# A change to a kernel

A Trainium2 kernel in Tile. Each change is traced through the code before it is run; then its result is given, and at the end why.

## The inputs

From the reference program:

~~~python
D_MODEL = 1024
BATCH = 1
SEQ = 256
DEPTH = 1
CONV_A_WIDTH = 512
CONV_A_K = 3
DN_HEADS = 8
DN_DK = 128
DN_DV = 128
DN_CONV_K = 5
CHUNK = 64
DN_QK = DN_HEADS * DN_DK
DN_VW = DN_HEADS * DN_DV
N_BRANCH = 2
D_FF = 2816
N_MOD = 9
EPS = 1e-6
SPLIT_SIZES = (
    CONV_A_WIDTH,
    CONV_A_WIDTH,
    CONV_A_WIDTH,
    2 * DN_QK + DN_VW,
    DN_VW,
    4 * DN_HEADS,
    N_BRANCH * D_MODEL,
)
IN_COLS = sum(SPLIT_SIZES)
SPLIT_OFFSETS = tuple(int(v) for v in np.cumsum(SPLIT_SIZES)[:-1])
DEPTH_2 = 2
N_MIXERS = 2
N_ATTN_LAYERS = (DEPTH_2 + 1) // 2
N_MLSTM_LAYERS = DEPTH_2 // 2
DA_HEADS = 8
DA_HEAD_DIM = 64
DA_V_DIM = 2 * DA_HEAD_DIM
DA_PROJ = 3 * DA_HEADS * 2 * DA_HEAD_DIM
Q_BLOCK = 128
REL_BUCKETS = 32
REL_MAX_DIST = 128
ML_HEADS = 4
ML_V_DIM = D_MODEL // ML_HEADS
ML_QK_DIM = ML_V_DIM // 2
ML_CHUNK = 64
CONV_WIDTH = 4
ML_QK_WIDTH = 2 * ML_HEADS * ML_QK_DIM
ML_V_WIDTH = ML_HEADS * ML_V_DIM
D_FF_2 = 4 * D_MODEL
_drawn_inputs = setup_inputs
def setup_inputs(seed=0):
    out = dict(first_inputs(seed))
    for name, value in second_inputs(seed + 1).items():
        if name != "x":
            out[name + "_2"] = value
    return out
def setup_inputs(seed=0):
    import zlib
    import numpy as np
    out = dict(_drawn_inputs(seed))
    spreads = {}
    factors = {'norm_ffn1': 4.169,
     'dn_norm': 8.0,
     'norm_ffn2': 7.014,
     'attn_lambda_q1_2': 8.0,
     'mlstm_norm_2': 2.844,
     'mlstm_b_i_2': 64.0,
     'mlstm_conv_b_2': 33.446,
     'mlstm_head_norm_2': 3.848}
    for name, (base, spread) in spreads.items():
        noise = np.random.default_rng([zlib.crc32(name.encode()), seed]).standard_normal(out[name].shape)
        drawn = base * np.exp(spread * noise) if base else spread * noise
        out[name] = __import__('jax').numpy.asarray(drawn.astype(out[name].dtype))
    for name, factor in factors.items():
        out[name] = (out[name] * factor).astype(out[name].dtype)
    return out
~~~

## The kernel

This version passes the check below. Parts that the changes do not touch are left out, as marked.

~~~python
from collections import deque
from contextlib import ExitStack
import numpy as np
import concourse.bass as bass
import concourse.tile as tile
from concourse import mybir
from concourse._compat import with_exitstack
F32 = mybir.dt.float32
F32R = mybir.dt.float32r
I32 = mybir.dt.int32
AF = mybir.ActivationFunctionType
ALU = mybir.AluOpType
AX = mybir.AxisListType
PSUM = bass.MemoryType.PSUM
P = 128
D = 1024
S = 256
KT = D // P
EPS = 1e-6
DFF = 2816
# ... lines 21 to 27 stand in the diff
NRAW1 = 5
NSLOT1 = 4
NFIRST = 7
def _plan(stages):
    plan = []
    if "ffn1" not in stages:
        for v in range(9):
            plan += [("ada", "w_ada", "ada", (v, k)) for k in range(0, KT, 2)]
    def cols(name, c0, c1):
        plan.append(("w", name, "cols", (c0, c1)))
    def rows(name, k0, tag="w"):
        plan.append((tag, name, "rows", (k0,)))
    def ada(v):
        return [("ada", "w_ada", "ada", (v, k)) for k in range(0, KT, 2)]
    def ffn(nm, extra=()):
        extra = deque(extra)
        n0 = 0
        if nm == "ffn1":
            n0 = NFIRST
            for n in range(0, NFIRST - 3, 2):
                rows(f"w_{nm}_down", n)
        for n in range(n0, NFF):
            cols(f"w_{nm}_up", n * P, DFF + n * P)
            if n % 2 == 1 and n >= 3:
                rows(f"w_{nm}_down", n - 3)
            if extra and n >= 2:
                plan.append(extra.popleft())
        rows(f"w_{nm}_down", NFF - 2)
        assert not extra
    def mlp(l):
        for n in range(0, NFF2, 2):
            cols(f"mlp_w1_2[{l}]", n * P, (n + 1) * P)
            if n >= 2:
                rows(f"mlp_w2_2[{l}]", n - 2)
        rows(f"mlp_w2_2[{l}]", NFF2 - 2)
    if "ffn1" in stages:
        sc, sh = ([("adac", "w_ada", "adac", (v, j)) for j in range(KT // 2)] for v in (1, 0))
        a, b = ([("w", "w_ffn1_up", "kmaj", (2 * j, n0, n1)) for j in range(KT // 2)] for n0, n1 in FIRST)
        plan += [sc[0], sh[0], a[0]]
        for j in range(1, KT // 2):
            plan += [sc[j], b[j - 1], sh[j], a[j]]
        plan.append(b[-1])
        ffn("ffn1", ada(2) + ada(4) + ada(3))
    if "mixer" in stages:
        z0 = 4608
        for i in range(0, NLATE, 2):
            cols("w_in", z0 + i * P, z0 + (i + 1) * P)
        pend = deque(ada(5) + ada(7) + ada(6) if "ffn1" in stages else [])
        def spare():
            if pend:
                plan.append(pend.popleft())
        for hp in range(4):
            for r in (1, 0, 2):
                c0 = 1536 + r * 1024 + hp * 256
                cols("w_in", c0, c0 + P)
        for i in range(NLATE, 8, 2):
            cols("w_in", z0 + i * P, z0 + (i + 1) * P)
            spare()
        ca = [r * 512 + i * P for i in range(4) for r in range(3)]
        for i in range(0, 12, 2):
            cols("w_in", ca[i], ca[i + 1])
            if i % 4 == 0:
                spare()
        for i in (4, 6, 0, 2):
            c0 = 6688 + ((i + 4) % 8) * P
            cols("w_in", c0, c0 + P)
            spare()
            if i == 6:
                for n in range(0, 8, 4):
                    plan.append(("w", "w_a_out", "k4", (n * P,)))
        for i in range(0, 8, 2):
            c0 = 5664 + i * P
            cols("w_in", c0, c0 + P)
            spare()
        for i in range(0, 8, 2):
            cols("w_b_out", i * P, (i + 1) * P)
            if i >= 2:
                rows("w_out", i - 2)
        rows("w_out", 6)
    if "ffn2" in stages:
        ffn("ffn2", ada(8) if "ffn1" in stages else ())
    if "attn" in stages:
        for i in range(0, 8, 2):
            cols("attn_w_in_2", i * P, (i + 1) * P)
            cols("attn_w_in_2", D + i * P, D + (i + 1) * P)
            plan.append(("w", "attn_w_in_2", "wide", (2 * D + i * P,)))
        for i in range(0, 8, 2):
            rows("attn_w_out_2", i)
    if "mlp0" in stages:
        mlp(0)
    if "mlstm" in stages:
        for h in range(4):
            cols("mlstm_w_in_2", h * P, 512 + h * P)
            plan.append(("w", "mlstm_w_in_2", "wide", (D + 2 * h * P,)))
        for i in range(0, 8, 2):
            cols("mlstm_w_in_2", 2 * D + i * P, 2 * D + (i + 1) * P)
        for i in range(0, 8, 2):
            rows("mlstm_w_out_2", i)
    if "mlp1" in stages:
        mlp(1)
    return plan
def _chunk(w, how, at):
    if how == "cols":
        return np.concatenate(
            [w[:, c:c + P].reshape(KT, P, P).transpose(1, 0, 2).reshape(P, D) for c in at], 1)
    if how == "wide":
        return w[:, at[0]:at[0] + 2 * P].reshape(KT, P, 2 * P).transpose(1, 0, 2).reshape(P, 2 * D)
    if how == "k4":
        return w[:, at[0]:at[0] + 4 * P].reshape(4, P, 4, P).transpose(1, 2, 0, 3).reshape(P, 2 * D)
    if how == "rows":
        return w[at[0] * P:(at[0] + 2) * P].reshape(2, P, D).transpose(1, 0, 2).reshape(P, 2 * D)
    if how == "ada":
        v, k = at
        return w[k * P:(k + 2) * P, v * D:(v + 1) * D].reshape(2, P, D).transpose(1, 0, 2).reshape(P, 2 * D)
    if how == "kmaj":
        k, n0, n1 = at
        t = np.stack([w[k * P:(k + 2) * P, c + n * P:c + (n + 1) * P].reshape(2, P, P)
                      for n in range(n0, n1) for c in (0, DFF)], 2)
        t = t.transpose(1, 0, 2, 3).reshape(P, -1)
        return np.concatenate([t, np.zeros((P, 2 * D - t.shape[1]), t.dtype)], 1)
    if how == "adac":
        v, j = at
        c = v * D + j * S
        return w[:, c:c + S].reshape(KT, P, S).transpose(1, 0, 2).reshape(P, 2 * D)
    raise ValueError(how)
def _fm(v):
    v = np.asarray(v).reshape(-1)
    return np.ascontiguousarray(v.reshape(-1, P).T)
def _rep(v):
    v = np.asarray(v).reshape(1, -1)
    return np.broadcast_to(v, (P, v.shape[1]))
def _pad(v):
    v = np.asarray(v)
    out = np.zeros((P, v.shape[1]), v.dtype)
    out[:v.shape[0]] = v
    return out
def _vectors(i):
    out = {}
    out["b_ada"] = _fm(i["b_ada"])
    for n in ("norm_ffn1", "norm_mix", "norm_ffn2", "norm_final", "attn_norm_2", "mlstm_norm_2",
              "mlp_norm_2", "final_norm_2", "dn_norm", "attn_subln_2", "mlstm_conv_b_2",
              "mlstm_head_norm_2"):
        out[n] = _fm(i[n])
    for n in ("conv_a", "conv_dn", "mlstm_conv_w_2"):
        w = np.asarray(i[n])[0]
        out[n] = w.reshape(w.shape[0], -1, P).transpose(2, 1, 0).reshape(P, -1)
    out["a_log"] = np.concatenate([_rep(i["a_log_fwd"]), _rep(i["a_log_bwd"])], 1)
    out["dt_bias"] = np.concatenate([_rep(i["dt_bias_fwd"]), _rep(i["dt_bias_bwd"])], 1)
    out["lam"] = np.concatenate([_rep(i[f"attn_lambda_{n}_2"]) for n in ("q1", "q2", "k1", "k2")], 1)
    out["rel"] = _pad(np.asarray(i["rel_bias_2"]))
    out["rel"][32] = 1.0
    out["b_if"] = _pad(np.stack([np.asarray(i["mlstm_b_i_2"])[0], np.asarray(i["mlstm_b_f_2"])[0]], 1))
    return out
def _t5_bucket(dist):
    n = np.maximum(dist, 0).astype(np.int64)
    d = np.maximum(n, 1).astype(np.float32)
    large = 16 + (np.log(d / np.float32(16)) / np.float32(np.log(128 / 16)) * np.float32(16)).astype(np.int32)
    return np.where(n < 16, n, np.minimum(large, 31))
def _constants():
    f = np.float32
    out = {}
    r = np.arange(P)
# ... lines 190 to 211 left out
class Stream:
    NRAW, NSLOT, AHEAD = 3, 3, 2
# ... lines 214 to 226 left out
    def load(self, c):
        nc = self.k.nc
        while self.loaded <= min(c, len(self.plan) - 1):
            _, _, how, at = self.plan[self.loaded]
# ... lines 231 to 238 left out
    def prep(self):
# ... lines 240 to 249 left out
        if kind == "ada":
# ... lines 251 to 257 left out
            if kt == KT - 1:
                self.todo.append((self.used + 1, v, self.acc))
        else:
# ... lines 261 to 268 left out
            self.ready.append((hi, lo, (name, how, at, half)))
# ... lines 270 to 283 left out
    def reduce(self, now=False):
        while self.todo and (now or self.todo[0][0] < self.used):
            _, v, acc = self.todo.popleft()
# ... lines 287 to 290 left out
    def next(self, name, ahead=AHEAD):
        self.fill(ahead + 1)
        hi, lo, what = self.ready.popleft()
        assert what[0] == name, (what, name)
        self.used += 1
        self.reduce()
        return hi, lo
class Kern:
    def __init__(self, ctx, tc, arg, voff, coff, plan, stages):
# ... lines 300 to 307 left out
        self.st = Stream(self, plan)
# ... lines 309 to 330 left out
    def unit(self, name):
        w = self.st.next(name)
# ... lines 333 to 355 left out
    def later(self, n, fn):
        self.lag.append([n, fn])
    def flush(self, all=False):
        now, self.lag = self.lag, []
        for e in now:
            e[0] -= 1
            if e[0] > 0 and not all:
                self.lag.append(e)
            else:
                e[1]()
    def tick(self, n=1):
        for _ in range(n):
            for g in list(self.side):
                try:
                    next(g)
# ... lines 371 to 377 left out
    def rsqrt(self, out, x, n, sh=None):
# ... lines 379 to 383 left out
        for _ in range(3):
# ... lines 385 to 397 left out
    def ada_cols(self, npe, ps=None):
        nc = self.nc
        raw, (v, j) = self.st.take()
        raw = raw.rearrange("p (k c) -> p k c", k=KT)
        acc = self.first.tile([P, 2, S], F32, tag="acc", name="acc1", bufs=2)
        for k in range(npe):
            a, c = acc[:, k % 2], self.cact[:, k:k + 1]
            if k < 2:
                nc.vector.tensor_scalar(a, raw[:, k], c, None, op0=ALU.mult)
            else:
                nc.vector.scalar_tensor_tensor(a, raw[:, k], c, a, op0=ALU.mult, op1=ALU.add)
        if ps is None:
            ps = self.first_ps
        ps = ps[:, 4 * j + 2 * v:4 * j + 2 * v + 2]
        m = self.mods[:, v * KT + 2 * j:v * KT + 2 * j + 2]
        def products():
            for i in range(2):
                s = slice(i * P, (i + 1) * P)
                for k in range(npe, KT):
                    nc.tensor.matmul(ps[:, i:i + 1], lhsT=raw[:, k, s], rhs=self.cact[:, k:k + 1],
                                     start=i == 0 and k == npe, stop=False, skip_group_check=True)
        def sums():
            for i in range(2):
                for e in range(2):
                    nc.tensor.matmul(ps[:, i:i + 1], lhsT=acc[:, e, i * P:(i + 1) * P], rhs=self.ones,
                                     start=npe == KT and e == 0, stop=e == 1, skip_group_check=npe < KT)
        def out():
            nc.vector.tensor_tensor(m, ps, self.vec("b_ada", v * KT + 2 * j, 2), op=ALU.add)
        return products, sums, out
# ... lines 427 to 446 left out
    def first_products(self, done):
        name = "w_ffn1_up"
        st = self.st
        banks = [[self.acc2() for _ in range(4)], [self.up2() for _ in range(3)]]
        accs = [[b[:, i] for b in bs for i in range(2)] for bs in banks]
        def part(g, kt, mid=()):
            wh, wl = st.next(name, 0)
# ... lines 454 to 463 left out
        self.first_ada[0][2]()
        t = self.first_t(0)
        _, sums, out = self.first_ada[1]
        sums()
        st.fill(1)
        out()
        st.fill(2)
        self.first_x(t)()
        for j in range(KT // 2):
            more = j < KT // 2 - 1
            if more:
                products, sums, out = self.ada_cols(NDVE)
            st.fill(3)
            part(0, 2 * j)
            if more:
# ... lines 479 to 482 left out
                products, sums, out = self.ada_cols(NDVE)
            else:
                st.fill(5)
# ... lines 486 to 488 left out
            st.fill(2)
            part(1, 2 * j, (products, sums) if more else ())
            if more:
                st.fill(2)
                out()
                st.fill(3)
                self.first_x(t)()
            else:
                self.flush()
            part(1, 2 * j + 1)
    def mod(self, v):
        return self.mods[:, v * KT:(v + 1) * KT]
    def sq_start(self):
        self.ssum = self.work.tile([P, 2, S], F32, tag="ssum", name="ssum", bufs=1)
    def sq_add(self, j):
        nc = self.nc
        h = self.h[:, 2 * j:2 * j + 2]
        if j == 0:
            nc.scalar.activation(self.ssum, h, AF.Square)
            return
        sq = self.work.tile([P, 2, S], F32, tag="sq", name="sq", bufs=2)
        nc.scalar.activation(sq, h, AF.Square)
        nc.gpsimd.tensor_tensor(self.ssum, self.ssum, sq, op=ALU.add)
    def norm_sum(self):
        nc = self.nc
        if self.sqs is not None:
            return self.norm_sum2()
        ps = self.up()
        for b in range(2):
            for i in range(2):
                nc.tensor.matmul(ps[:, b:b + 1], lhsT=self.ssum[:, i, b * P:(b + 1) * P], rhs=self.ones,
                                 start=i == 0, stop=i == 1)
        m = self.small.tile([P, 2], F32, tag="nm", name="nm")
        nc.vector.tensor_scalar(m, ps[:, 0:2], 1.0 / D, EPS, op0=ALU.mult, op1=ALU.add)
        self.rtok = self.work.tile([P, 2], F32, tag="rtok", name="rtok")
        self.rsqrt(self.rtok, m, 2)
    def norm_sum2(self):
        nc = self.nc
        ps = self.up()
        for b in range(2):
            for k in range(KT):
                nc.tensor.matmul(ps[:, 2 * b:2 * b + 2], lhsT=self.sqs[k // 2][:, k % 2, b * P:(b + 1) * P],
                                 rhs=self.wsq[:, k], start=k == 0, stop=k == KT - 1)
        m = self.small.tile([P, 2, 2], F32, tag="nm2", name="nm2")
        r = self.work.tile([P, 2, 2], F32, tag="rtok2", name="rtok2", bufs=1)
        nc.vector.tensor_scalar(m, ps[:, 0:4].rearrange("p (b k) -> p k b", b=2), 1.0 / D, None, op0=ALU.mult)
        nc.vector.tensor_scalar(m[:, 0], m[:, 0], EPS, None, op0=ALU.add)
        nc.vector.scalar_tensor_tensor(m[:, 1], m[:, 0], EPS, m[:, 1], op0=ALU.mult, op1=ALU.add)
        self.rsqrt(r.rearrange("p a b -> p (a b)"), m.rearrange("p a b -> p (a b)"), 4)
        self.rtok1, self.rtok = r[:, 0], r[:, 1]
    def spread(self, ps, tok, c0=0):
        for b in range(2):
            self.nc.tensor.matmul(ps[:, c0 + b * P:c0 + (b + 1) * P],
                                  lhsT=tok[:, b:b + 1].to_broadcast([P, P]), rhs=self.const("ident"),
                                  start=True, stop=True)
    def norm_spread(self):
        ps = self.up()
        self.spread(ps, self.rtok)
        self.rs = self.work.tile([P, S], F32, tag="rs", name="rs", bufs=1)
        self.nc.scalar.copy(self.rs, ps)
        if self.sqs is not None:
            ps = self.up()
            self.spread(ps, self.rtok1)
            self.r1 = self.r1_tile
            self.nc.scalar.copy(self.r1, ps)
            self.sqs = None
    def new_x(self):
        self.xh = self.xpool.tile([P, KT, S], F32R, tag="xh", name="xh")
        self.xl = self.xpool.tile([P, KT, S], F32R, tag="xl", name="xl")
        return self.xh, self.xl
    def wide_x(self, es, s):
        p = self.xwp = es.enter_context(self.tc.tile_pool(name="xw", bufs=1, side="right"))
        x = [p.tile([P, KT, SX], F32R, name=n) for n in ("xwh", "xwl")]
        s = s.unsqueeze(2).to_broadcast([P, KT, 2])
        self.nc.scalar.copy(x[0][:, :, S:], s)
        self.nc.vector.tensor_sub(x[1][:, :, S:], s, x[0][:, :, S:].bitcast(F32))
        return x
    def x_late(self, j, a, x):
        nc = self.nc
        for k in (2 * j, 2 * j + 1):
            nc.scalar.mul(x[0][:, k, :S], self.h[:, k], a[:, k:k + 1])
        def low():
            for k in (2 * j, 2 * j + 1):
                nc.vector.scalar_tensor_tensor(x[1][:, k, :S], self.h[:, k], a[:, k:k + 1],
                                               x[0][:, k, :S].bitcast(F32), op0=ALU.mult, op1=ALU.subtract)
        self.later(1, low)
    def x_full(self, a, s):
        nc = self.nc
# ... lines 577 to 584 stand in the diff
                nc.vector.scalar_tensor_tensor(t[k], self.h[:, k], a[:, k:k + 1], self.rs,
                                               op0=ALU.mult, op1=ALU.mult)
            for k in ks:
                nc.scalar.activation(x[0][:, k], t[k], AF.Identity, bias=s[:, k:k + 1])
            def low(ks=ks, t=t):
                for k in ks:
                    nc.vector.scalar_tensor_tensor(x[1][:, k], t[k], s[:, k:k + 1], x[0][:, k].bitcast(F32),
                                                   op0=ALU.add, op1=ALU.subtract)
            self.later(1, low)
            yield
    def late_bias(self, ps):
        b = self.small.tile([P, 1], F32, tag="lbias", name="lbias", bufs=8)
        self.nc.vector.tensor_copy(b, ps[:, S:S + 1])
        return b
    def mod_gain(self, v, norm):
        a = self.small.tile([P, KT], F32, tag="gain", name="gain")
        self.nc.vector.scalar_tensor_tensor(a, self.mod(v), 1.0, self.vec(norm), op0=ALU.add, op1=ALU.mult)
        return a
    def late(self):
        self.held, self.groups = deque(), 0
    def group(self, fn):
        self.groups += 1
        self.held.append(fn)
        if self.groups == 1:
            self.norm_sum()
        elif self.groups == 2:
            self.norm_spread()
        if self.groups >= 2:
            while self.held:
                self.held.popleft()()
    def down_start(self):
        self.accs = [self.acc2() for _ in range(KT // 2)]
        self.acc = [self.accs[n // 2][:, n % 2] for n in range(KT)]
    def down(self, name, kts, first, last, xs, end=None):
        if not last:
            for i, (xh, xl) in enumerate(xs):
                wh, wl = self.unit(name)
                for n in range(KT):
                    s = slice(n * P, (n + 1) * P)
# ... lines 624 to 630 stand in the diff
            for i, (xh, xl) in enumerate(xs):
                self.mm3(self.acc[n], w[i][0][:, s], w[i][1][:, s], xh, xl, False, i == len(xs) - 1)
            if n % 2:
                end(n // 2)
        self.flush(True)
    def end_step(self, gate, late):
        nc = self.nc
        double = isinstance(late, tuple) and late[0] == "double"
        if double:
            _, late, x = late
            self.sqs = []
        elif late is not None:
            late, x = late
        if not double:
            self.sq_start()
        def end(j):
            ks = (2 * j, 2 * j + 1)
            if gate is None:
                nc.vector.tensor_tensor(self.h[:, 2 * j:2 * j + 2], self.accs[j], self.h[:, 2 * j:2 * j + 2],
                                        op=ALU.add)
            else:
                for k in ks:
                    nc.vector.scalar_tensor_tensor(self.h[:, k], self.acc[k], gate[:, k:k + 1], self.h[:, k],
                                                   op0=ALU.mult, op1=ALU.add)
            self.flush()
            if late is not None:
                self.x_late(j, late, x)
            if double:
                sq = self.sqp.tile([P, 2, S], F32, name="sqd")
                nc.scalar.activation(sq, self.h[:, 2 * j:2 * j + 2], AF.Square)
                self.sqs.append(sq)
            else:
                self.sq_add(j)
        return end
    def swiglu(self, nm, gate_v, late, wide=None, after_wide=None, first=None):
        nc = self.nc
        up, dn = f"w_{nm}_up", f"w_{nm}_down"
        g = {}
        with ExitStack() as es:
            fp = es.enter_context(self.tc.tile_pool(name=nm, bufs=2))
            if first is None:
                self.down_start()
            def product(n, a, b):
                gf = fp.tile([P, S], F32, tag="gf", name="gf", bufs=4)
                a(gf)
                b(gf)
                gh = fp.tile([P, S], F32R, tag="gh", name="gh", bufs=8 if first else 6)
                gl = fp.tile([P, S], F32R, tag="gl", name="gl", bufs=8 if first else 6)
                self.split(gf, gh, gl)
                g[n] = (gh, gl)
            def silu(ps):
                sa = fp.tile([P, S], F32, tag="sa", name="sa", bufs=3)
                nc.scalar.activation(sa, ps, AF.Silu)
                return sa
            def whole(n, sa, ps):
                product(n, lambda gf: None, lambda gf: nc.vector.tensor_tensor(gf, ps, sa, op=ALU.mult))
            n0 = 0
            if first is not None:
                n0 = NFIRST
                self.first_products(lambda n, a, b: whole(n, silu(a), b))
                first.close()
                self.down_start()
                for n in range(0, NFIRST - 3, 2):
                    self.down(dn, None, n == 0, False, [g.pop(n), g.pop(n + 1)])
            for n in range(n0, NFF):
                if wide is not None and 2 * n < NLATE:
                    pa = self.up(SX)
                    self.unit_cols(pa, up, wide)
                    sa = fp.tile([P, S], F32, tag="sa", name="sa", bufs=3)
                    def gate_a(pa=pa, sa=sa):
                        t = fp.tile([P, S], F32, tag="ta", name="ta", bufs=2)
                        nc.vector.tensor_tensor(t, pa[:, :S], self.rs, op=ALU.mult)
                        nc.scalar.activation(sa, t, AF.Silu, bias=self.late_bias(pa))
                    self.group(gate_a)
                    pb = self.up(SX)
                    self.unit_cols(pb, up, wide)
                    def gate_b(pb=pb, sa=sa, n=n):
                        def a(gf):
                            nc.vector.tensor_tensor(gf, pb[:, :S], self.rs, op=ALU.mult)
                        def b(gf):
                            nc.vector.scalar_tensor_tensor(gf, gf, self.late_bias(pb), sa, op0=ALU.add, op1=ALU.mult)
                        product(n, a, b)
                    if 2 * n + 2 == NLATE:
                        self.flush()
                    self.group(gate_b)
                    if 2 * n + 2 == NLATE:
# ... lines 717 to 758 left out
    def bias_job(self):
# ... lines 760 to 774 left out
        for _ in range(6):
# ... lines 776 to 793 left out
    def attn_core(self, hp, q, k, bank):
# ... lines 795 to 802 left out
        def logits(i):
            lgs = []
            for m in range(2):
# ... lines 806 to 809 left out
                lgs.append(lg)
# ... lines 811 to 878 left out
        for i in range(2):
# ... lines 880 to 884 left out
            self.ys.append((yh, yl))
    def attention(self, late):
        nc = self.nc
        x = (self.xh, self.xl)
        with ExitStack() as es:
# ... lines 890 to 896 left out
            for hp in range(4):
                qk = []
                for nm in "qk":
                    t = ap.tile([P, 2, S], F32, tag=nm, name=nm, bufs=2)
                    qk.append(t)
# ... lines 902 to 913 left out
                self.side.append(self.attn_core(hp, qk[0], qk[1], bank))
# ... lines 915 to 1049 left out
    def dn_inverse(self):
# ... lines 1051 to 1074 left out
        for _ in range(3):
# ... lines 1076 to 1090 left out
        for _ in range(3):
# ... lines 1092 to 1195 left out
    def dn_rest(self):
# ... lines 1197 to 1200 left out
        while live or h < 8:
            if h < 8 and len(live) < 4:
                live.append(self.dn_solve(h))
                h += 1
            for g in list(live):
                try:
                    next(g)
# ... lines 1208 to 1210 left out
    def mixer(self, wide, wide_es, late):
        nc = self.nc
        nm = "w_in"
        with ExitStack() as es:
# ... lines 1215 to 1223 left out
            self.side.append(self.x_full(self.gain_mix, self.mod(3)))
            for n in range(NLATE):
# ... lines 1226 to 1230 left out
                if n == NLATE - 1:
# ... lines 1232 to 1239 left out
            with self.tc.tile_pool(name="mix1", bufs=1) as m1:
# ... lines 1241 to 1267 left out
                for hp in range(4):
                    kqv = []
                    for r in (1, 0, 2):
                        t = m1.tile([P, 2, S], F32, tag=f"qkv{r}", name=f"qkv{r}", bufs=2)
                        kqv.append(t)
# ... lines 1273 to 1276 left out
                        if hp == 0 and r == 1:
# ... lines 1278 to 1281 left out
                            self.side.append(chain())
                    pairs.append(kqv)
                for n in range(NLATE, 8):
# ... lines 1285 to 1295 left out
            self.side.append(self.dn_rest())
# ... lines 1297 to 1471 left out
    def mlstm(self, late):
# ... lines 1473 to 1475 left out
        with ExitStack() as es:
# ... lines 1477 to 1514 left out
            for h in range(4):
# ... lines 1516 to 1520 left out
                if h == 0:
                    pg = self.up()
                    for k in range(KT):
                        self.mm3(pg[:64], wgh[:, k], wgl[:, k], x[0][:, k], x[1][:, k], k == 0, k == KT - 1)
                    self.group(lambda: self.side.append(self.ml_gates(pg)))
                pv = self.unit_wide(nm, x)
                def evac(pv=pv, h=h):
                    for b in range(2):
                        nc.scalar.mul(self.v[:, b, h * S:(h + 1) * S], pv[b], self.rtok[:, b:b + 1])
                self.group(evac)
                def core(h=h, qk=qk):
                    for _ in range(4 if h == 0 else 2):
                        yield
                    yield from self.ml_core(h, *qk)
                self.side.append(core())
            for n in range(8):
                ps = self.up()
                self.unit_cols(ps, nm, x)
                while n // 2 not in self.ym:
                    self.flush()
                    self.tick()
                gated(n, ps)
            nm = "mlstm_w_out_2"
            assert not self.side
            self.down_start()
            for i in range(3):
                self.down(nm, None, i == 0, False, [ys[2 * i], ys[2 * i + 1]])
            self.flush(True)
            self.down(nm, None, False, True, [ys[6], ys[7]], self.end_step(None, late()))
    def h_settle(self):
        if not self.unsettled:
            return
        self.unsettled = False
        for k in range(KT):
            self.nc.vector.scalar_tensor_tensor(self.h[:, k], self.h[:, k], self.vec("norm_final", k, 1), self.r1,
                                                op0=ALU.mult, op1=ALU.mult)
    def first_late(self, a, x):
        for j in range(KT // 2):
            self.x_late(j, a, x)
        self.flush(True)
    def run(self):
        nc, arg, st = self.nc, self.arg, self.stages
        self.xpool = self.pool("x", 1)
        self.dram = self.ctx.enter_context(self.tc.tile_pool(name="dram", bufs=1, space=bass.MemoryType.DRAM))
        self.vecs = self.keep.tile([P, arg["vecs"].shape[1]], F32, name="vecs")
        self.consts = self.keep.tile([P, arg["consts"].shape[1]], F32, name="consts")
        self.h = self.keep.tile([P, KT, S], F32, name="h")
        self.cact = self.keep.tile([P, KT], F32, name="cact")
        self.ones = self.keep.tile([P, 1], F32, name="ones")
        self.mods = self.keep.tile([P, 9 * KT], F32, name="mods")
        self.wsq = self.keep.tile([P, KT, 2], F32, name="wsq")
        self.r1_tile = self.keep.tile([P, S], F32, name="r1")
        self.unsettled = False
        self.sqs = None
        es0 = ExitStack()
        self.first = es0.enter_context(self.tc.tile_pool(name="first", bufs=1, side="right"))
        c = self.small.tile([P, KT], F32, tag="c", name="c")
        nc.sync.dma_start(c, arg["c"])
        self.st.load(2)
        nc.scalar.dma_start(self.h, arg["x"])
        nc.scalar.dma_start(self.vecs, arg["vecs"])
        nc.scalar.dma_start(self.consts[:, :P], arg["consts"][:, :P])
        nc.vector.memset(self.ones, 1.0)
        nc.scalar.activation(self.cact, c, AF.Silu)
        self.sq_start()
        if "ffn1" in st:
            sq = self.first.tile([P, 3, 2, S], F32, name="sq1")
            h = self.h.rearrange("p (j a) s -> p j a s", a=2)
            nc.scalar.activation(self.ssum, h[:, 0], AF.Square)
            nc.scalar.activation(sq[:, 0], h[:, 1], AF.Square)
            for j in (1, 2):
                nc.vector.tensor_tensor(sq[:, j], h[:, j + 1], h[:, j + 1], op=ALU.mult)
            for j in (1, 2, 0):
                nc.vector.tensor_tensor(self.ssum, self.ssum, sq[:, j], op=ALU.add)
            self.new_x()
            self.gain1 = self.first.tile([P, KT], F32, name="gain1")
            self.first_ps = self.up()
            self.first_ada = [self.ada_cols(6, self.acc2()[:, 0])]
            products, sums, _ = self.first_ada[0]
            products()
# ... lines 1601 to 1607 stand in the diff
                self.sq_add(j)
            self.st.start()
        nc.scalar.dma_start(self.consts[:, P:], arg["consts"][:, P:])
        w = self.vec("norm_final")
        nc.vector.tensor_copy(self.wsq[:, :, 0], self.ones.to_broadcast([P, KT]))
        nc.vector.tensor_tensor(self.wsq[:, :, 1], w, w, op=ALU.mult)
        if "ffn1" not in st:
            es0.close()
        wes = ExitStack()
        late = {}
        def wide(v, norm):
            def fn():
                self.gain_mix = self.keep.tile([P, KT], F32, name=f"gain{v}")
                nc.vector.scalar_tensor_tensor(self.gain_mix, self.mod(v + 1), 1.0, self.vec(norm),
                                               op0=ALU.add, op1=ALU.mult)
                self.xw = self.wide_x(wes, self.mod(v))
                return self.gain_mix, self.xw
            return fn
        def plain(g):
            def fn():
                return g, self.new_x()
            return fn
        def none():
            return None
        def double():
            self.unsettled = True
            self.sqp = self.fin.enter_context(self.tc.tile_pool(name="sqp", bufs=4, side="right"))
            a = self.keep.tile([P, KT], F32, name="gain_da")
            nc.vector.tensor_tensor(a, self.vec("norm_final"), self.vec("attn_norm_2"), op=ALU.mult)
            return "double", a, self.new_x()
        before = {"mixer": wide(3, "norm_mix"), "ffn2": wide(6, "norm_ffn2"), "attn": plain(self.vec("attn_norm_2")),
                  "mlp0": plain(self.vec("mlp_norm_2", 0, KT)), "mlstm": plain(self.vec("mlstm_norm_2")),
                  "mlp1": plain(self.vec("mlp_norm_2", KT, KT)), None: none}
        if st[0] != "ffn1":
            self.first_late(*before[st[0]]())
        self.fin = self.ctx.enter_context(ExitStack())
        for i, name in enumerate(st):
            nxt = st[i + 1] if i + 1 < len(st) else None
            late = before[nxt]
            if name == "ffn1":
                self.swiglu("ffn1", 2, late, first=es0)
            elif name == "mixer":
                self.mixer(self.xw, wes, late)
            elif name == "ffn2":
                self.late()
                self.side.append(self.x_full(self.gain_mix, self.mod(6)))
                def after_wide():
                    wes.close()
                    if nxt == "attn":
                        self.side.append(self.bias_job())
                self.swiglu("ffn2", 8, double if nxt == "attn" else late, self.xw, after_wide)
                if nxt is None:
                    self.norm_out("norm_final")
            elif name == "attn":
                if i == 0:
                    self.side.append(self.bias_job())
                    self.drain()
                self.attention(late)
            elif name == "mlstm":
                self.mlstm(late)
            else:
                self.mlp(int(name[-1]), late)
                if name == "mlp1":
                    self.norm_out("final_norm_2")
        if st[-1] not in ("ffn2", "mlp1"):
            nc.sync.dma_start(arg["out"], self.h)
    def norm_out(self, norm):
        nc = self.nc
        self.norm_sum()
        self.norm_spread()
        for j in range(KT // 2):
            for k in (2 * j, 2 * j + 1):
                nc.vector.scalar_tensor_tensor(self.h[:, k], self.h[:, k], self.vec(norm, k, 1), self.rs,
                                               op0=ALU.mult, op1=ALU.mult)
            q = nc.scalar if j % 2 else nc.sync
            q.dma_start(self.arg["out"][:, 2 * j:2 * j + 2], self.h[:, 2 * j:2 * j + 2])
@with_exitstack
def tile_kernel(ctx, tc, arg, voff, coff, plan, stages):
    with tc.manual_schedule():
        Kern(ctx, tc, arg, voff, coff, plan, stages).run()
ALL = ("ffn1", "mixer", "ffn2", "attn", "mlp0", "mlstm", "mlp1")
def _arrays(inputs, stages=ALL):
# ... lines 1690 to 1692 left out
    for c, (_, name, how, at) in enumerate(plan):
# ... lines 1694 to 1698 left out
    voff, _ = _offsets(vecs)
    coff, _ = _offsets(consts)
# ... lines 1701 to 1715 left out
def kernel(**inputs):
# ... lines 1717 to 1720 left out
    arg = {n: nc.dram_tensor(f"in_{n}", a.shape, mybir.dt.from_np(a.dtype), kind="ExternalInput").ap()
           for n, a in arrays.items()}
    arg["out"] = nc.dram_tensor("out_h", (P, KT, S), F32, kind="ExternalOutput").ap()
# ... lines 1724 to 1728 left out
~~~

## The check

Each version is built for the chip and then run in the instruction-level simulator with its race detector on. The run must end, and the outputs must be finite and agree with the reference within bounds. A version can fail by a data race, a semaphore race, a deadlock, NaN or inf, wrong values, a read of memory that it has not written, or a refusal by the build. The simulator fills memory that was never written with NaN and refuses most reads of bytes that still belong to an earlier tile. Tile gives a tile its slot at its first write; tiles of one tag take their slots in the order in which the code first writes them, while other ready work may be reordered; a deadlock over slots is found when the kernel is built.

## Change 1, to the kernel above

~~~diff
--- before.py
+++ after.py
@@ -21,7 +21,7 @@
 DFF2 = 4096
 NFF = DFF // P
 NFF2 = DFF2 // P
-NLATE = 6
+NLATE = 8
 SX = S + 2
 FIRST = ((0, 4), (4, 7))
 NDVE = 7
@@ -577,8 +577,7 @@
         while self.groups < 2:
             yield
         x = self.new_x()
-        for j in range(KT // 2):
-            ks = (2 * j, 2 * j + 1)
+        for ks in ((0,), (1,), (2,), (3,), (4, 5), (6, 7)):
             t = {}
             for k in ks:
                 t[k] = self.xwp.tile([P, S], F32, tag="xt", name="xt", bufs=4)
@@ -624,7 +623,7 @@
                     self.mm3(self.acc[n], wh[:, s], wl[:, s], xh, xl,
                              first and i == 0 and n % 2 == 0, False)
             return
-        w = [self.st.next(name) for _ in xs]
+        w = [self.st.next(name, self.st.AHEAD - i) for i in range(len(xs))]
         self.flush()
         for n in range(KT):
             s = slice(n * P, (n + 1) * P)
@@ -1601,7 +1600,7 @@
             self.norm_sum()
             sums()
             self.norm_spread()
-            self.first_ada.append(self.ada_cols(4))
+            self.first_ada.append(self.ada_cols(6))
             self.first_ada[1][0]()
         else:
             for j in range(KT // 2):
~~~

### Trace

1. The hunks, in order:
   - `NLATE` goes from 6 to 8. It sets the wide column loops of the mixer and ffn2, and two loops of `_plan`.
   - `x_full` runs over six groups of k instead of four pairs (tag "xt", 4 slots).
   - The last branch of `down` passes `AHEAD - i` to `next`.
   - The second `first_ada` entry uses `ada_cols(6)` instead of 4 (tag "acc", `first_ps`).

2. `ada_cols(6)`: does every PSUM column still get its full sum? VectorE folds k=0..5 into `acc[:, k % 2]`, where k=0,1 write and k=2..5 add. `products` then runs k=6,7 for i=0,1. `start` is true only at i=0, k=6. By the Trainium skill's PSUM page that clears the bank's bits, so the i=1, k=6 column overwrites and k=7 adds. `sums` adds both acc halves. All eight k are covered, and `first_ada[0]` already uses 6.

3. `down` with two xs: i=0 calls `next(name, 2)`, so `fill(3)` and one pop; i=1 calls `next(name, 1)`, so `fill(2)`, already satisfied by the two remaining, and one pop. One prepared entry remains beside two held, which is three against `NSLOT` 3. The old form asked for a fourth at i=1. Both calls still pop under the name assertion, so demand on slots only falls.

4. `x_full`: the groups (0),(1),(2),(3),(4,5),(6,7) name every k once. Each takes one or two "xt" tiles, read by `low` at the next flush. Could four slots block? Even (2),(3),(4,5) unflushed hold 4. The old pairs filled four in two steps, so the new grouping holds no more over any two steps. How ticks and flushes alternate in the mixer is left out. Values: `t[k]` is keyed by k, and `low` binds `ks` and `t` as defaults, so no late binding error arises.

5. `NLATE` in the ffn2 code: wide n satisfies 2n < 8, so n=0..3. The plan gives a `cols` entry per n, and `unit_cols` is called twice per n, for halves a and b. At n=3, 2n+2 = 8 meets the closing branch. The equality is still reachable, since 8 is even. The rest of that branch is left out.

6. `NLATE` in the mixer plan: z columns come at i=0,2,4,6 before the qkv entries, and `range(NLATE, 8)` in the code is empty. All eight z tiles are therefore in the first loop on both sides, and the weight names agree.

7. The other consequence in `_plan`: `for i in range(NLATE, 8, 2)` also called `spare()`. Does every modulation chunk still enter the plan? `pend` is `ada(5) + ada(7) + ada(6)`, each with k=0,2,4,6, so 12 entries.
   - Before: the z tail (i=6) gave 1; the `ca` loop at i=0,4,8 gave 3; `(4, 6, 0, 2)` gave 4; the 5664 loop gave 4. That totals 12.
   - After: 0+3+4+4 = 11.

   The leftover entry is the last one, `("ada", "w_ada", "ada", (6, 6))`. Nothing later drains `pend`, and no assertion covers it, unlike `assert not extra` in `ffn`. ffn2 adds only `ada(8)`.

8. Who then writes `mods[:, 48:56]`, vector 6? The stream queues a reduction only under `if kt == KT - 1`, kt=7, which belongs to the half of chunk k=6. Without that chunk `todo` never receives v=6. `ada_cols` handles only v=1 and 0 in ffn1, and `mods` has no memset in `run`. The last line of `reduce` is left out, but it takes its v from `todo`. Vectors 5 and 7 come earlier in `pend`, with all four chunks each, so they complete.

9. The first reader: the mixer's `late` is `wide(6, "norm_ffn2")`. It calls `wide_x(wes, self.mod(6))`, and `self.nc.scalar.copy(x[0][:, :, S:], s)` reads those eight columns. `x_full(self.gain_mix, self.mod(6))` reads them again as the bias. The tile `mods` itself has been written in other columns, so it has a slot. These bytes hold the simulator's NaN fill, and the copy carries NaN into the wide operand and the ffn2 matmuls.

10. Weighing: the missing (6, 6) chunk is certain on every schedule. Nothing printed fails earlier, though omitted mixer lines leave some doubt about space. The root is an unwritten read, which could also be reported as G. Since the tile is partly written and the bytes are filled with NaN, the forecast is NaN on the way.

Verdict before the run: it produces NaN or inf (chance of passing: 4 in 100).

### Result

The version read memory that it had not written, or went out of bounds.

~~~text
RuntimeError: Attempt to read data for sbuf tensor mods_94 (id: 11) accessed memory that's uninitialized
~~~

## Trying a fix

Steps 7 to 9 found this fault. The message's `mods_94` is the tile `mods`; its unwritten bytes are most likely columns 48 to 55, vector 6. `spare()` sits in the emptied `range(NLATE, 8, 2)` loop, so the twelfth entry, (6, 6), never leaves `pend`.

~~~diff
--- before.py
+++ after.py
@@ -83,5 +83,5 @@
         for i in range(NLATE, 8, 2):
             cols("w_in", z0 + i * P, z0 + (i + 1) * P)
-            spare()
+        spare()
         ca = [r * 512 + i * P for i in range(4) for r in range(3)]
         for i in range(0, 12, 2):
~~~

The call now runs once whatever `NLATE` is, so the count is 1 + 3 + 4 + 4 = 12 and vector 6 gets all four chunks. Later modulation chunks return to their old places among the weights, ahead of `wide(6, "norm_ffn2")`. Only the z weights before this call have moved. The build accepted the wider loops, so space is probably sound; a race that the first fault hid is a remaining risk. Chance of passing: 88 in 100.

The patched version passed the check.

The pass confirms that the twelfth modulation chunk was what the plan lacked; the patched version was not run on a chip. The patch cures the fault: the chunk is loaded and reduced. It keeps `NLATE = 8` and every other hunk, and adds no ordering beyond the restored load. A call in the `for hp in range(4)` loop would run four times and would also empty `pend`, since `spare` does nothing on an empty queue, but it would move modulation chunks earlier in the plan; that was not run. Nothing asserts that `pend` ends empty, so a later recount could slip silently.

## Why change 1 failed

The deciding rule is that a version can fail by a read of memory that it has not written; the check states it. Before the change, one pass of the z tail loop supplied the remaining `spare()`, so calls and entries were equal although nothing asserted it. A chip would be harmed too: by the code the shift for ffn2 is never computed, so ffn2 would take leftover bytes (not run).

The trace in hindsight. The fault was found, but the forecast kind was not met: the trace expected NaN, and the run refused the read first. Step 7 decided it with its count of calls against entries. Step 9 is false in "the copy carries NaN into the wide operand": the simulator stopped at the uninitialized read. Step 10 repeats this in "the forecast is NaN on the way". The first result settles step 10's doubt about space, since the build finished. Steps 3, 4, 5 and 8 lean on left-out lines of `fill`, the mixer, the closing ffn2 branch and `reduce`. The message supports step 8's unwritten `mods`, and the patched version keeps the edits of steps 2 to 5 and passes.

To carry over. When a constant that bounds a plan loop changes, recount the side calls inside that loop against the queue they drain, and check that something asserts the queue is empty. In this simulator, a copy that is certain to read never-written columns is reported at the read, even when other columns of the tile were written.
